# A change to a kernel

A Trainium2 kernel in raw Bass. Each change is traced through the code before it is run; then its result is given, and at the end why.

## The inputs

From the reference program:

~~~python
D_MODEL = 1024
BATCH = 1
SEQ = 512
DEPTH = 2
DEC_BATCH = 1
DEC_SEQ = 1024
PAST_LEN = 128
EPS = 1e-6
N_EVEN = (DEPTH + 1) // 2
N_ODD = DEPTH // 2
W_A = D_MODEL
S5_GROUP = 16
S5_GROUPS = W_A // S5_GROUP
S5_STATE = 64
MLA_HEADS = D_MODEL // 128
MLA_NOPE = 128
MLA_ROPE = 64
MLA_V = 128
W_B = MLA_HEADS * MLA_V
Q_LORA = (3 * D_MODEL) // 8
KV_LORA = D_MODEL // 4
ROPE_THETA = 10000.0
Q_BLOCK = 128
MLA_SCALE = (MLA_NOPE + MLA_ROPE) ** -0.5
W_C = D_MODEL
MLSTM_HEADS = 4
MLSTM_DH = W_C // MLSTM_HEADS
CONV_WIDTH = 3
CONV_PAD = CONV_WIDTH // 2
W_D = D_MODEL
GLA_HEADS = 4
GLA_DK_TOTAL = W_D // 2
GLA_DK = GLA_DK_TOTAL // GLA_HEADS
GLA_DV = W_D // GLA_HEADS
GATE_RANK = 16
GATE_TAU = 16.0
CHUNK = 64
EVEN_SPLITS = (W_A, W_A, Q_LORA, KV_LORA, MLA_ROPE, W_B)
IN_EVEN = sum(EVEN_SPLITS)
ODD_SPLITS = (W_C, W_C, W_C, W_C, 4 * MLSTM_HEADS, GLA_DK_TOTAL, GLA_DK_TOTAL, W_D, W_D, 2 * GATE_RANK)
IN_ODD = sum(ODD_SPLITS)
F32 = jnp.float32
~~~

The reference program's inputs, by name, type and shape:

~~~text
x_prompt: float32 [1, 512, 1024]
x_sample: float32 [1, 1024, 1024]
pre_norm: float32 [2, 1024]
post_norm: float32 [2, 1024]
e_w_in: float32 [1, 1024, 3776]
e_lam_re: float32 [1, 2, 64, 64]
e_lam_im: float32 [1, 2, 64, 64]
e_log_dt: float32 [1, 2, 64]
e_b_re: float32 [1, 2, 64, 64, 16]
e_b_im: float32 [1, 2, 64, 64, 16]
e_c_re: float32 [1, 2, 64, 16, 64]
e_c_im: float32 [1, 2, 64, 16, 64]
e_d_skip: float32 [1, 1024]
e_w_glu: float32 [1, 1024, 1024]
e_q_norm: float32 [1, 384]
e_w_uq: float32 [1, 384, 1536]
e_kv_norm: float32 [1, 256]
e_w_ukv: float32 [1, 256, 2048]
e_w_out: float32 [1, 2048, 1024]
o_w_in: float32 [1, 1024, 7216]
o_conv_w: float32 [1, 3, 1024]
o_conv_b: float32 [1, 1024]
o_w_q: float32 [1, 4, 256, 256]
o_w_k: float32 [1, 4, 256, 256]
o_gate_b: float32 [1, 16]
o_c_norm: float32 [1, 1024]
o_w_gate2: float32 [1, 2, 16, 512]
o_gate2_b: float32 [1, 2, 512]
o_d_norm: float32 [1, 1024]
o_w_out: float32 [1, 2048, 1024]
~~~

## The kernel

This version passes the check below. Parts that the changes do not touch are left out, as marked.

~~~python
from contextlib import ExitStack
import math
import numpy as np
import concourse.bass as bass
from concourse import mybir
F32 = mybir.dt.float32
F32R = mybir.dt.float32r
ALU = mybir.AluOpType
ACT = mybir.ActivationFunctionType
AX_X = mybir.AxisListType.X
P = 128
D = 1024
KT = D // P
LP, LS = 512, 1024
T = LP + LS
# ... lines 16 to 21 left out
QL, KVL, ROPE = 384, 256, 64
CW = QL + KVL + ROPE
HEADS, NOPE, VD = 8, 128, 128
MLA_SCALE = (NOPE + ROPE) ** -0.5
G5, GC, ST = 64, 16, 64
CH = 8
NCS, NCP = LS // CH, LP // CH
IN_ODD = 7216
O_U, O_V, O_O, O_Z, O_G, O_Q, O_K, O_VD, O_ZD, O_LR = 0, 1024, 2048, 3072, 4096, 4112, 4624, 5136, 6160, 7184
MH, MD = 4, 256
# ... lines 32 to 37 left out
class Stage:
# ... lines 39 to 56 left out
    def sb(self, name, shape, dt=F32):
        return self.ctx.enter_context(self.nc.sbuf_tensor(f"{self.tag}_{name}", shape, dt))
    def ps(self, name, shape):
        return self.ctx.enter_context(self.nc.psum_tensor(f"{self.tag}_{name}", shape, F32))
    def sem(self, name):
        self.sems.append(self.ctx.enter_context(self.nc.semaphore(f"{self.tag}_{name}")))
        return self.sems[-1]
    def block(self):
        return self.nc.Block()
def token_rows(x, t0, i):
    if i < LP // P:
        src = x.rearrange("(n t) c -> t n c", t=CH)
# ... lines 69 to 105 left out
class AttentionStart:
    KC = 5
# ... lines 108 to 115 left out
def even_front(nc, d, after):
# ... lines 117 to 119 left out
    NC = NCS + NCP
# ... lines 121 to 146 left out
    with Stage(nc, "ef") as s:
# ... lines 148 to 191 left out
        ring = [s.ps(f"ring{k}", [P, 512]) for k in range(3)]
# ... lines 193 to 197 left out
        after.bank = pb
# ... lines 199 to 216 left out
        with s.block() as block:
            @block.sync
            def _(sp):
                def x_load(i):
                    if i >= 4:
                        sp.wait_ge(tp_done, i - 3)
                    src = token_rows(d["x_prompt"] if i < LP // P else d["x_sample"], 0, i)
# ... lines 224 to 256 left out
                def lag_load(b):
# ... lines 258 to 260 left out
                    for t in range(CH):
                        at = (CH - 1 - t) * GC
# ... lines 263 to 351 left out
            def _(act):
                def w_hi(k):
# ... lines 354 to 359 left out
                    act.activation(a, b, ACT.Copy).then_inc(whi_done, 1)
# ... lines 361 to 368 left out
                def h_hi(i):
                    act.wait_ge(hf_done, 2 * (i + 1))
                    act.activation(hhi[:, :, i * P:(i + 1) * P], hf[i % 2].rearrange("p (k t) -> p k t", k=KT), ACT.Copy).then_inc(hi_done, 1)
                def store(x):
                    n = place[x]
                    src = stage[n % 4]
                    act.wait_ge(evac_done, n + 1)
                    if x[0] == "y":
                        b, g = divmod(x[1], 2)
                        to = d["gt"][b // 2 * P:(b // 2 + 1) * P, :].rearrange("p (b j g n) -> p b g j n", b=2, j=2, g=2)[:, b % 2, g]
                        act.dma_start(to, src[:, 0:2 * NC].rearrange("p (j n) -> p j n", j=2)).then_inc(out_done[n % 4], 16)
# ... lines 380 to 382 left out
                    if kind == "u":
                        to = d["uc"][k * P:(k + 1) * P, :].rearrange("(t c) (g n) -> (c g) t n", c=GC, g=8)
                        to = to[:, :, 0:NCP] if c == 0 else to[:, 4 * (c - 1):4 * c, NCP:NC]
                        act.dma_start(to, src[:, :].rearrange("p (t n) -> p t n", t=8 if c == 0 else 4)).then_inc(out_done[n % 4], 16)
                        return
                    to, first = {"za": (d["za"], 8), "zb": (d["zb"], 16), "c": (d["q2"], 24), "kr": (d["q2"], 24), "ks": (d["q2"], 24)}[kind]
                    act.dma_start(to[(k - first) * P:(k - first + 1) * P, c * 512:(c + 1) * 512], src[:, :]).then_inc(out_done[n % 4], 16)
                def block_diag(b):
# ... lines 391 to 393 left out
                    for h in range(2):
                        r = slice(64 * h, 64 * h + 64)
                        for x, sign in enumerate((1.0, -1.0)):
                            one = bp[r, x, 0, 0, TC - GC:TC]
                            both = bass.AP(one.tensor, one.offset, [one.ap[0], (TC + GC, 2), (TC, 2), (1, GC)])
                            act.activation(bbd[b % 2][r, x, :, :, h * GC:(h + 1) * GC], both, ACT.Copy, scale=sign).then_inc(bbd_done, 1)
                def turn_copy(b):
                    act.wait_ge(tn_done, 2 * (b + 1))
                    for dr, c0, to in ((0, NCP, 0), (1, 0, NCS)):
                        act.activation(tn[:, :, dr, :, to:to + NCP], tn[:, :, dr, :, c0:c0 + NCP], ACT.Copy).then_inc(tc_done, 1)
                def evac(x):
# ... lines 405 to 410 left out
                    else:
                        act.wait_ge(grp_done, x[1] + 1)
                        func = ACT.Silu if tiles[order[x[1]][0]][0] in ("za", "zb") else ACT.Copy
                        act.activation(stage[n % 4][:, :], ring[x[1] % 3][:, :], func).then_inc(evac_done, 1)
                    if n:
                        store(outs[n - 1])
                def lag_copy(b):
# ... lines 418 to 420 left out
                    for to, at in ((slice(0, 7), slice(TC, 2 * TC - GC)), (slice(8, 15), slice(GC, TC))):
                        act.activation(rows[:, :, to, :].rearrange("p j l c -> p j (l c)"),
                                       pk[0:2 * GC, :].rearrange("p (j n) -> p j n", j=2)[:, :, at], ACT.Copy).then_inc(row_copy, 1)
# ... lines 424 to 464 left out
                for b in range(NB + 1):
                    first = LEAD + b * PER
                    if b < NB:
                        for j in range(2):
# ... lines 469 to 471 left out
                            act.activation(btr[j].rearrange("p x n -> p (x n)"), pb[j], ACT.Copy).then_inc(btr_done, 1)
# ... lines 473 to 485 left out
                for k in range(KT):
                    done = catch_up(NG - 5 + k // 2, done)
                    act.wait_ge(after.first_in[k], 16)
                    act.activation(grouped(after.whi[:, k:k + 1, :]), by_group(after.wraw[:, k:k + 1, :]), ACT.Copy).then_inc(after.whi_done, 1)
                    act.wait_ge(after.raw_in[k % 4], 16 * (k // 4 + 1))
                    act.activation(after.ghi[:, k, :], after.raw[k % 4][:, :], ACT.Copy).then_inc(after.ghi_done, 1)
# ... lines 492 to 496 left out
            def _(dve):
# ... lines 498 to 506 left out
                def scale(i):
# ... lines 508 to 637 left out
                def turns(b):
# ... lines 639 to 641 left out
                    for dr in range(2):
                        at = slice(NCP, NC) if dr == 0 else slice(0, NCS)
# ... lines 644 to 698 left out
                def unrotate(b):
# ... lines 700 to 704 left out
                    for to, x, y in ((o[0], 0, 0), (o[1], 1, 0), (tt_[0], 1, 1), (tt_[1], 0, 1)):
                        tt(to, z[x], c[y], ALU.mult).then_inc(po_mul, 1)
# ... lines 707 to 731 left out
            def _(pe):
# ... lines 733 to 791 left out
                def chunk_out(b):
# ... lines 793 to 797 left out
                    for j in range(2):
# ... lines 799 to 801 left out
                        for x in range(2):
                            for dr in range(2):
                                at = GC * (1 - dr)
                                for g in range(2):
# ... lines 806 to 808 left out
                                    mm = pe.matmul(out[g], cp[b % 2][r, x, dr, j, at:at + TC], h, start=False, stop=end, skip_group_check=True)
# ... lines 810 to 851 left out
def glu(nc, d, start, after):
    NW, NG, KC = D // W256, 6, 5
# ... lines 854 to 857 left out
    with Stage(nc, "gl") as s:
# ... lines 859 to 872 left out
        ring = [s.ps(f"ring{k}", [P, 512]) for k in range(4)]
# ... lines 874 to 889 left out
        def cut(c):
            return slice(c * 512, (c + 1) * 512)
        def made(t, h):
            return KT + 2 * (t - 1) + h + 1 if t else KT
        with s.block() as block:
            @block.sync
            def _(sp):
# ... lines 897 to 899 left out
                def latents(i):
                    if i >= 2:
                        sp.wait_ge(cf_out[i % 2], 16)
                    sp.dma_start(cf[i % 2][:, :, :], d["q2"][0:KC * P, cut(chunk[i])].rearrange("(k p) t -> p k t", p=P)).then_inc(cf_in[i % 2], 16)
# ... lines 904 to 923 left out
                for g in range(4, TG):
# ... lines 925 to 929 left out
                    if g - 5 in NORM:
                        i = NORM.index(g - 5)
                        sp.wait_ge(cn_done, KC * (i + 1))
                        sp.dma_start(d["q2"][0:KC * P, cut(chunk[i])].rearrange("(k p) t -> p k t", p=P), cf[i % 2][:, :, :]).then_inc(cf_out[i % 2], 16)
                        if i == 0:
                            latents(2)
                    if g == TG - 2:
                        sp.wait_ge(grp_done, 3 * NG)
                        sp.wait_ge(w_ready, made(2, 1))
                        for u, done in enumerate((after.first_in, after.second_in)):
                            sp.wait_ge(cf_out[u], 16)
                            sp.dma_start(after.cf[u][:, :, :], d["q2"][0:KC * P, cut(chunk[u])].rearrange("(k p) t -> p k t", p=P)).then_inc(done, 16)
# ... lines 942 to 958 left out
            def _(act):
                def w_high(t):
# ... lines 961 to 965 left out
                    for h in range(2):
                        n = slice(h * P, (h + 1) * P)
                        act.activation(grouped(whi[u][:, :, n]), by_group(wraw[u][:, :, n]), ACT.Copy).then_inc(whi_done, 1)
                def high(i):
# ... lines 970 to 972 left out
                    act.activation(ghi[c][:, k, :], raw[i % 4][:, :], ACT.Copy).then_inc(ghi_done, 1)
# ... lines 974 to 981 left out
                def gate(g):
# ... lines 983 to 985 left out
                    act.activation(sg[g % 2][:, :], start.bank[g] if g < 2 else ring[g % 4][:, :], ACT.Sigmoid).then_inc(sg_done, 1)
# ... lines 987 to 1012 left out
            def _(dve):
# ... lines 1014 to 1018 left out
                def normed(i):
                    a = acc[i % 2]
                    for x, n in enumerate((QL, KVL)):
                        dve.wait_ge(ss_mm, 2 * i + x + 1)
                        dve.tensor_scalar(a[:, cut(x)], a[:, cut(x)], 1.0 / n, EPS, ALU.mult, ALU.add).then_inc(ms_done, 1)
                def scaled(i):
# ... lines 1025 to 1029 left out
                    for k in range(KC):
                        dve.scalar_tensor_tensor(cf[i % 2][:, k, :], cf[i % 2][:, k, :], gcol[:, k:k + 1], a[:, cut(int(k >= 3))],
# ... lines 1032 to 1045 left out
            def _(pe):
                def squares(i):
# ... lines 1048 to 1052 left out
                    for x, ks in enumerate((range(3), range(3, KC))):
                        for k in ks:
                            mm = pe.matmul(acc[i % 2][:, cut(x)], ones[:, :], sq[:, k, :], start=(k == ks[0]), stop=(k == ks[-1]))
# ... lines 1056 to 1063 left out
                for j in range(1, 3):
                    gh, gl = ghi[chunk[j]], glo[chunk[j]]
                    for f in range(KT):
                        pe.wait_ge(glo_done, j * KT + f + 1)
                        for h in range(2):
                            out, wc = ring[(2 * j + h) % 4][:, :], slice(h * P, (h + 1) * P)
# ... lines 1070 to 1074 left out
                for g in range(NG, TG):
# ... lines 1076 to 1082 left out
                    for f in range(KT):
                        pe.matmul(ring[g % 4][:, :], whi[u][:, f, wc], ghi[c][:, f, :], start=(f == 0), stop=False)
                        pe.matmul(ring[g % 4][:, :], whi[u][:, f, wc], glo[c][:, f, :], start=False, stop=False)
                        mm = pe.matmul(ring[g % 4][:, :], wlo[u][:, f, wc], ghi[c][:, f, :], start=False,
                                       stop=(f == KT - 1))
                    mm.then_inc(grp_done, 1)
def attention(nc, d, ahead, start):
    KC = 5
# ... lines 1091 to 1112 left out
        elif r in (9, 10) and h + 1 < HEADS:
            out = [("q", h + 1, r - 8)]
        return out
    opening = [("k", 0, 1), ("q", 0, 1), ("r", 0, 1), ("k", 0, 2), ("q", 0, 2), ("r", 0, 2)]
# ... lines 1117 to 1126 stand in the diff
            ring_items += [("t", n - 2, g) for g in range(parts(n - 2))]
        if n < STEPS:
            ring_items += fillers(n)
            proj += fillers(n)
    slot = {x: i for i, x in enumerate(ring_items)}
    made = {x: i + 1 for i, x in enumerate(proj)}
    roped = {x: i for i, x in enumerate([x for x in opening if x[0] == "r"])}
    with Stage(nc, "at") as s:
        chi, clo = s.sb("chi", [P, KC, T], F32R), s.sb("clo", [P, KC, T], F32R)
# ... lines 1136 to 1140 left out
        st = [s.sb(f"st{u}", [P, 4]) for u in range(3)]
        qnh, qnl, qr, knh, knl, krh, krl = (s.sb(x, [P, T], F32R) for x in ("qnh", "qnl", "qr", "knh", "knl", "krh", "krl"))
        vh, vl = (s.sb(x, [P, NT, 2, VD], F32R) for x in ("vh", "vl"))
        hraw = s.sb("hraw", [P, KC, P])
        s.sb("gap", [P, 40])
        cf, pos, pos_in = start.cf, start.pos, start.pos_in
        with Stage(nc, "ap") as o_:
            o_.sb("latents", [P, 2, KC, 512])
# ... lines 1149 to 1156 stand in the diff
        pth, ptl = ([s.sb(f"{x}{u}", [P, LS // P, 2, P], F32R) for u in range(2)] for x in ("pth", "ptl"))
        sc = [s.ps(f"sc{u}", [P, LS]) for u in range(2)]
        ring = [s.ps(f"ring{u}", [P, 512]) for u in range(3)]
        o = s.ps("o", [P, 512])
        const_in, third_in, rope_set, over = (s.sem(x) for x in ("const_in", "third_in", "rope_set", "over"))
        kr_in, kr_mul, kr_done, kr_hi, kr_split = (s.sem(x) for x in ("kr_in", "kr_mul", "kr_done", "kr_hi", "kr_split"))
        chi_done, clo_done = s.sem("chi_done"), s.sem("clo_done")
# ... lines 1164 to 1171 stand in the diff
            s.sem(x) for x in ("sc_done", "mx_done", "nm_done", "exp_done", "rs_done", "pr_done", "tr_done", "hi_done",
                               "lo_done", "o_done", "y_done"))
# ... lines 1174 to 1181 stand in the diff
        def table(x, c):
            if c == 0:
                return rope[:, x, :].rearrange("p (t n) -> p t n", t=CH)[:, :, 0:NCP]
            return rope[:, x, (c - 1) * 512:c * 512].rearrange("p (t n) -> p t n", t=4)
        def by_position(x, c):
            return x.rearrange("p (t n) -> p t n", t=4 if c else CH)
        def target(x, hi):
# ... lines 1189 to 1191 left out
            return {"q": (qnl, qnh), "k": (knl, knh)}[kind][hi][:, cut(c)]
# ... lines 1193 to 1197 left out
        with s.block() as block:
            @block.sync
            def _(sp):
# ... lines 1201 to 1206 left out
                def value_weights(p):
# ... lines 1208 to 1210 left out
                    for j in range(2):
                        at = (2 * (2 * p + j) + 1) * P
                        sp.dma_start(vraw[:, :, j, :], wkv[:, :, at:at + P]).then_inc(vw_in, 16)
                def rope_weights(p):
# ... lines 1215 to 1222 stand in the diff
                    sp.dma_start(d["qr"][p * P:(p + 1) * P, cut(c)], r1[i % 2][:, :]).then_inc(rope_out[i % 2], 16)
                def query_rope(h):
# ... lines 1225 to 1232 stand in the diff
                def z_load(m):
                    rows, t = place(m)
                    if m >= 3:
# ... lines 1236 to 1246 left out
                sp.dma_start(cf[0][:, :, :], d["q2"][0:KC * P, cut(chunk[2])].rearrange("(k p) t -> p k t", p=P)).then_inc(third_in, 16)
# ... lines 1248 to 1262 left out
                for n in range(STEPS + 6):
# ... lines 1264 to 1274 left out
                    if n == STEPS - 6:
                        sp.wait_ge(pj_mm, len(made))
# ... lines 1277 to 1281 left out
            def _(pool):
                def head_low(h):
                    pool.wait_ge(hhi_done, h + 1)
                    if h:
                        pool.wait_ge(pj_mm, made["k", h - 1, 0])
                    pool.tensor_tensor(hlo[:, :, :], (hraw if h else start.hraw)[:, :, :], hhi[:, :, :].bitcast(F32), ALU.subtract).then_inc(hlo_done, 1)
                def value_low(p):
                    pool.wait_ge(vhi_done, p + 1)
                    if p:
                        pool.wait_ge(pj_mm, made["v", p - 1, 1])
                    pool.tensor_tensor(wlv[:, :, :, :], vraw[:, :, :, :], whv[:, :, :, :].bitcast(F32), ALU.subtract).then_inc(vlo_done, 1)
                def rope_low(p):
# ... lines 1294 to 1301 stand in the diff
                    pool.tensor_copy(krh[:, t], kr2[:, 0, t]).then_inc(kr_hi, 1)
                    pool.wait_ge(kr_hi, i + 1)
# ... lines 1304 to 1310 stand in the diff
                    pool.wait_ge(qr_hi, 2 * h + (1 if long else 2))
                    pool.tensor_tensor(qr[64:P, t], qrr[64:P, t], qr[64:P, t].bitcast(F32), ALU.subtract).then_inc(qr_done, 1)
                    pool.wait_ge(qr_done, 2 * h + (1 if long else 2))
                head_low(0)
# ... lines 1315 to 1333 left out
            def _(act):
                def first_high(x, k):
                    act.wait_ge(start.first_in, 16)
                    act.activation(chi[:, k, cut(chunk[0])], cf[0][:, k, :], ACT.Copy).then_inc(chi_done, 1)
                def latent_high(i):
                    act.wait_ge(third_in if i == 2 else start.second_in, 16)
                    act.activation(chi[:, :, cut(chunk[i])], cf[i % 2][:, :, :], ACT.Copy).then_inc(chi_done, 1)
                def head_high(h):
                    if h:
                        act.wait_ge(hw_in, 32 * h)
                        act.wait_ge(pj_mm, made["k", h - 1, 0])
                    else:
                        act.wait_ge(start.head_in, 32)
                    act.activation(hhi[:, :, :], (hraw if h else start.hraw)[:, :, :], ACT.Copy).then_inc(hhi_done, 1)
                def value_high(p):
                    act.wait_ge(vw_in, 32 * (p + 1))
                    if p:
# ... lines 1351 to 1360 stand in the diff
                    act.activation(target(x, True), ring[slot[x] % 3][:, :], ACT.Copy).then_inc(ph_done, 1)
                def exponent(n):
                    u, ln = n % 3, tile_of(n)[2][1]
                    act.wait_ge(nm_done, n + 1)
                    if n >= 3:
                        act.wait_ge(tr_done, before(n - 2))
                    act.activation(pr[u][:, 0:ln], sc[n % 2][:, 0:ln], ACT.Exp, bias=st[u][:, 1:2],
                                   scale=MLA_SCALE, accum_out=st[u][:, 2:3]).then_inc(exp_done, 1)
                def scaled(n):
                    u, ln = n % 3, tile_of(n)[2][1]
                    act.wait_ge(rs_done, n + 1)
                    act.activation(pr[u][:, 0:ln], pr[u][:, 0:ln], ACT.Copy, scale=st[u][:, 3:4]).then_inc(pr_done, 1)
                def turned_high(n, g):
# ... lines 1374 to 1377 left out
                    act.activation(pth[m % 2][:, 4 * g:4 * g + 4, n % 2, :],
                                   ring[slot["t", n, g] % 3][:, :].rearrange("p (c q) -> p c q", q=P), ACT.Copy).then_inc(hi_done, 1)
# ... lines 1380 to 1384 left out
                for x in opening[0:2]:
                    project_high(x)
                act.wait_ge(pos_in, 32)
                for x in range(2):
# ... lines 1389 to 1398 stand in the diff
                        project_high(x)
                act.wait_ge(over, 1)
                for n in range(STEPS + 2):
                    h, r = divmod(n, 12)
# ... lines 1403 to 1423 left out
            def _(dve):
                tt = dve.tensor_tensor
                def first_low(x, k):
                    t = cut(chunk[0])
                    dve.wait_ge(chi_done, x + 1)
                    tt(clo[:, k, t], cf[0][:, k, :], chi[:, k, t].bitcast(F32), ALU.subtract).then_inc(clo_done, 1)
                def latent_low(i):
                    t = cut(chunk[i])
                    dve.wait_ge(chi_done, i + 2)
                    tt(clo[:, :, t], cf[i % 2][:, :, :], chi[:, :, t].bitcast(F32), ALU.subtract).then_inc(clo_done, 1)
                def key_rope(i):
                    c = chunk[i]
                    t = cut(c)
                    dve.wait_ge(kr_in, 16)
                    for x in range(2):
                        tt(by_position(kr2[:, x, t], c), by_position(kr2[:, x, t], c), table(x, c), ALU.mult).then_inc(kr_mul, 1)
                    dve.wait_ge(kr_mul, 2 * (i + 1))
                    tt(kr2[:, 0, t], kr2[:, 0, t], kr2[:, 1, t], ALU.add).then_inc(kr_done, 1)
                def query_rope(x):
                    _, p, c = x
                    i = roped[x]
# ... lines 1445 to 1455 stand in the diff
                    dve.wait_ge(ph_done, made[x])
                    dve.wait_ge(*reader(x))
                    tt(target(x, False), ring[slot[x] % 3][:, :], target(x, True).bitcast(F32), ALU.subtract).then_inc(pl_done, 1)
                def peak(n):
                    b, ln = st[n % 3], tile_of(n)[2][1]
# ... lines 1461 to 1466 left out
                def inverse(n):
                    b = st[n % 3]
                    dve.wait_ge(exp_done, n + 1)
                    dve.reciprocal(b[:, 3:4], b[:, 2:3]).then_inc(rs_done, 1)
                def turned_low(n, g):
                    m = n // 2
                    dve.wait_ge(hi_done, before(n) + g + 1)
                    tt(ptl[m % 2][:, 4 * g:4 * g + 4, n % 2, :], ring[slot["t", n, g] % 3][:, :].rearrange("p (c q) -> p c q", q=P),
                       pth[m % 2][:, 4 * g:4 * g + 4, n % 2, :].bitcast(F32), ALU.subtract).then_inc(lo_done, 1)
                def gated(m):
                    dve.wait_ge(o_done, m + 1)
                    dve.wait_ge(z_in[m % 3], 16 * (m // 3 + 1))
# ... lines 1479 to 1484 stand in the diff
                for x in opening[0:2]:
                    project_low(x)
                dve.wait_ge(rope_set, 2)
                query_rope(opening[2])
                latent_low(2)
                dve.sem_inc(over, 1)
                for x in opening[3:]:
# ... lines 1492 to 1498 left out
                dve.wait_ge(rope_done, 12)
# ... lines 1500 to 1520 left out
            def _(pe):
                def free(x):
                    i = slot[x]
                    if i < 3:
                        return
                    was = ring_items[i - 3]
# ... lines 1527 to 1533 stand in the diff
                    for i, ((ah, al), (bh, bl)) in enumerate(pairs):
                        pe.matmul(out, ah, bh, start=(i == 0), stop=False)
                        pe.matmul(out, ah, bl, start=False, stop=False)
                        mm = pe.matmul(out, al, bh, start=False, stop=(i == len(pairs) - 1))
                    return mm
                def project(x):
                    kind, h, c = x
                    free(x)
                    out = ring[slot[x] % 3]
                    if kind == "v":
                        pe.wait_ge(vlo_done, h + 1)
                        pe.wait_ge(clo_done, {2: 1, 3: 1, 4: 3, 5: 3}.get(c, 4))
                        for b in range(2):
                            t = slice((2 * c + b) * P, (2 * c + b + 1) * P)
                            mm = sums(out[:, b * 256:(b + 1) * 256].rearrange("p (j v) -> p j v", j=2),
                                      [((chi[:, 3 + k, t], clo[:, 3 + k, t]), (whv[:, k, :, :], wlv[:, k, :, :])) for k in range(2)])
                    else:
                        pe.wait_ge(hlo_done, h + 1)
                        pe.wait_ge(clo_done, 1 if kind == "k" and c == chunk[0] else chunk.index(c) + 2)
                        ks = range(3) if kind == "q" else range(3, KC)
                        mm = sums(out[:, :], [((hhi[:, k, :], hlo[:, k, :]), (chi[:, k, cut(c)], clo[:, k, cut(c)])) for k in ks])
                    mm.then_inc(pj_mm, 1)
                def rope_group(x):
# ... lines 1557 to 1566 stand in the diff
                    q = slice(t * P, (t + 1) * P)
                    if c == 0:
                        if r == 0:
                            pe.wait_ge(pl_done, made["q", h, 1] if h else made["q", 0, 2])
                            pe.wait_ge(qr_done, 2 * h + 1)
                            pe.wait_ge(kr_split, 3)
                        elif r == 4:
                            pe.wait_ge(pl_done, made["q", h, 2])
                        elif r == 8:
                            pe.wait_ge(pl_done, made["k", h, 0])
# ... lines 1577 to 1579 left out
                    out, k = sc[n % 2][:, cut(c)], slice(t0 + c * 512, t0 + (c + 1) * 512)
# ... lines 1581 to 1583 left out
                    pe.matmul(out, qr[:, q], krh[:, k], start=False, stop=False)
                    mm = pe.matmul(out, qr[:, q], krl[:, k], start=False, stop=True)
                    if c == parts(n) - 1:
                        mm.then_inc(sc_done, 1)
                def turn(n, g):
                    if g == 0:
                        pe.wait_ge(pr_done, n + 1)
                    free(("t", n, g))
                    for c in range(4):
                        mm = pe.transpose(ring[slot["t", n, g] % 3][:, c * P:(c + 1) * P], pr[n % 3][:, (4 * g + c) * P:(4 * g + c + 1) * P], ident[:, :])
                    mm.then_inc(tr_done, 1)
                def values(m, half):
                    h, t, (t0, ln) = tile_of(2 * m)
                    nb = ln // P
                    if half == 0:
                        pe.wait_ge(lo_done, before(2 * m + 2))
                        if m % 6 == 0:
                            pe.wait_ge(pl_done, made["v", h // 2, 5])
                        elif m % 6 == 4:
                            pe.wait_ge(pl_done, made["v", h // 2, 1])
                        if m:
                            pe.wait_ge(y_done, m)
                    for c in range(half * nb // 2, (half + 1) * nb // 2):
                        for k, (a, b) in enumerate(((vh, pth), (vh, ptl), (vl, pth))):
# ... lines 1608 to 1611 left out
                for x in opening:
# ... lines 1613 to 1625 left out
class FirstPass:
    NT1 = 3
    KO = 2 * D // P
    def __init__(self, nc, outer, tag, w_out, yt, even):
# ... lines 1630 to 1634 left out
        with Stage(nc, tag) as s:
# ... lines 1636 to 1640 left out
            if not even:
                s.sb("gap", [P, 4 * D])
                self.whi.append(s.sb("whi1", [P, D], F32R))
                self.wlo.append(s.sb("wlo1", [P, D], F32R))
                self.raw.append(s.sb("raw2", [P, D]))
                self.xt.append(s.sb("xt1", [P, D]))
# ... lines 1647 to 1666 left out
    def high(self, act, i):
        act.wait_ge(self.raw_in[i % 3], 16 * (i // 3 + 1))
        act.activation(self.whi[i][:, :], self.raw[i % 3][:, :], ACT.Copy).then_inc(self.whi_done, 1)
        act.wait_ge(self.p_in[i % 4], 16 * (i // 4 + 1))
        act.activation(self.yhi[:, :, self.order[i], :], self.piece(i), ACT.Copy).then_inc(self.phi_done, 1)
# ... lines 1672 to 1718 left out
def out_projection(nc, d, tag, pre, post, segments, even, odd=None):
# ... lines 1720 to 1729 left out
    with Stage(nc, tag) as s:
# ... lines 1731 to 1733 left out
        if even:
# ... lines 1735 to 1737 left out
            pre.raw.append(s.sb("raw2", [P, D]))
            pre.xt.append(s.sb("xt1", [P, D]))
# ... lines 1740 to 1783 left out
        with s.block() as block:
            @block.sync
            def _(sp):
# ... lines 1787 to 1795 left out
                def residual(m):
# ... lines 1797 to 1799 left out
                    for part, src in tokens(x, m):
                        sp.dma_start(xt[m % 2][part, :], src).then_inc(x_in[m % 2], 16)
# ... lines 1802 to 1863 left out
            def _(act):
# ... lines 1865 to 1871 left out
                def h_hi(i):
                    act.wait_ge(odd.hf_done, 2 * (i + 1))
                    act.wait_ge(mm_done, total - 2 + i // 2)
                    act.activation(hhi[:, i, :, :], hx[i % 2][:, :].rearrange("p (k t) -> p k t", k=KT), ACT.Copy).then_inc(odd.hi_done, 1)
                def w_hi(k):
# ... lines 1877 to 1882 left out
                    act.activation(hwhi[k], hraw[k], ACT.Copy).then_inc(odd.whi_done, 1)
                for i in range(pre.made, KO):
                    pre.high(act, i)
                for x, out, m in segs:
# ... lines 1887 to 1894 left out
                    for part, to in tokens(out, m):
                        act.dma_start(to, xt[u][part, :]).then_inc(out_done[u], 16)
# ... lines 1897 to 1912 left out
            def _(dve):
                def scale(i):
                    st = hss[i % 2]
                    dve.wait_ge(odd.sq_done, i + 1)
                    dve.tensor_scalar(st[:, 1:2], st[:, 0:1], 1.0 / D, EPS, ALU.mult, ALU.add).then_inc(odd.ms_done, 1)
                    dve.wait_ge(odd.rt_done, i + 1)
                    dve.reciprocal(st[:, 3:4], st[:, 2:3]).then_inc(odd.rs_done, 1)
                    dve.wait_ge(odd.rs_done, i + 1)
                    dve.tensor_scalar(hx[i % 2][:, :], hx[i % 2][:, :], st[:, 3:4], None, ALU.mult).then_inc(odd.xn_done, 1)
# ... lines 1922 to 1935 left out
                for x, out, m in segs:
                    u = m % 2
                    st = ss[u]
                    dve.wait_ge(sq_done, m + 1)
                    dve.tensor_scalar(st[:, 1:2], st[:, 0:1], 1.0 / D, EPS, ALU.mult, ALU.add).then_inc(ms_done, 1)
                    dve.wait_ge(rt_done, m + 1)
                    dve.reciprocal(st[:, 3:4], st[:, 2:3]).then_inc(rs_done, 1)
# ... lines 1943 to 2017 left out
def odd_front(nc, d, start, cell):
# ... lines 2019 to 2055 left out
    def slot(n):
# ... lines 2057 to 2074 left out
    with Stage(nc, "of") as s:
# ... lines 2076 to 2094 left out
        sb_ = s.sb("sb", [P, NT, GV])
# ... lines 2096 to 2105 left out
        st = [small[:, 108 + 4 * u:112 + 4 * u] for u in range(2)]
# ... lines 2107 to 2127 left out
        ring = [s.ps(f"ring{k}", [P, 512]) for k in range(3)]
# ... lines 2129 to 2131 left out
        cell.bank = [pk[:, 0:512], pk[:, 512:1024], po[:, 0:512], po[:, 512:1024], pa[:, :]]
# ... lines 2133 to 2157 left out
        with s.block() as block:
            @block.sync
            def _(sp):
# ... lines 2161 to 2260 left out
                for dst, src in ((m_f, d["m_upto"]), (m_b, d["m_from"])):
                    sp.dma_start(dst[:, :], src[:, :]).then_inc(mask_in, 16)
# ... lines 2263 to 2322 left out
            def _(act):
                def w_hi(k):
# ... lines 2325 to 2330 left out
                    act.activation(whi[buf(k)], raw_of(k), ACT.Copy).then_inc(whi_done, 1)
# ... lines 2332 to 2339 left out
                def h_hi(i):
                    act.wait_ge(hf_done, 2 * (i + 1))
                    act.activation(hhi[i // 4][:, :, i % 4 * P:(i % 4 + 1) * P], hf[i % 2].rearrange("p (k t) -> p k t", k=KT), ACT.Copy).then_inc(hi_done, 1)
                def store(i):
# ... lines 2344 to 2347 left out
                    src = stage[i % 4]
                    act.wait_ge(evac_done, i + 1)
                    name, j = tiles[k]
                    if kind == "t":
                        col = (0 if name == "vd" else D) + j * P
                        to = d["tmo"][c * 512:(c + 1) * 512, col:col + P].rearrange("(i p) f -> p i f", p=P)
                        act.dma_start(to, src[:, :].rearrange("p (i f) -> p i f", i=4)).then_inc(out_done[i % 4], 16)
                        return
                    row = (GH + j if name == "k" else j) * P
                    act.dma_start(d[home[name]][row:row + P, c * 512:(c + 1) * 512], src[:, :]).then_inc(out_done[i % 4], 16)
                def evac(x):
# ... lines 2359 to 2371 left out
                    act.activation(stage[i % 4][:, :], ring[i % 3][:, :] if i else start.first, func, scale=GK ** -0.5 if name == "q" else 1.0).then_inc(evac_done, 1)
# ... lines 2373 to 2389 left out
                def log_gate(h, a):
                    act.wait_ge(abs_done, 6 * h + 3 * a + 3)
                    act.activation(e[:, :], e[:, :], ACT.Exp, scale=-1.0).then_inc(e_done, 1)
                    act.wait_ge(e_done, 2 * h + a + 1)
                    act.activation(e[:, :], e[:, :], ACT.Ln, bias=1.0).then_inc(l_done, 1)
                def decays(h, a):
# ... lines 2396 to 2405 left out
                    for i, src in enumerate((chunks(x)[:, :, end], chunks(e[:, :])[:, :, end], chunks(x)[:, :, mid])):
                        act.activation(dc[:, a, i, :], src, ACT.Exp, scale=1 / 16).then_inc(dc_done, 1)
# ... lines 2408 to 2427 left out
                def state_out(h, m):
# ... lines 2429 to 2433 left out
                    to = sf[m % 2] if a == 0 else sb_[:, nx, :]
                    act.activation(to, state[g % 2][:, :], ACT.Copy, scale=dc[:, a, 2, nx:nx + 1]).then_inc(dec_done, 1)
                def sums(h, n):
                    g = h * NT + n
                    u = g % 2
                    act.wait_ge(o_mm, g + 1)
                    if g >= 2:
                        act.wait_ge(y_mm, g - 1)
                    act.activation(y[u][:, :], ob[u][:, 0:GV], ACT.Square, accum_out=st[u][:, 0:1]).then_inc(osq_done, 1)
                    act.wait_ge(oms_done, g + 1)
                    act.activation(st[u][:, 2:3], st[u][:, 1:2], ACT.Sqrt).then_inc(ort_done, 1)
                    act.wait_ge(ors_done, g + 1)
                    act.activation(y[u][:, :], ob[u][:, 0:GV], ACT.Copy, scale=st[u][:, 3:4]).then_inc(y_done, 1)
# ... lines 2447 to 2512 left out
            def _(dve):
# ... lines 2514 to 2517 left out
                def scale(i):
# ... lines 2519 to 2848 left out
def mlstm(nc, d, ahead, start):
# ... lines 2850 to 2869 left out
    ring_items, np_, ns_ = [], 0, 0
# ... lines 2871 to 2892 left out
    slot = {x: i for i, x in enumerate(ring_items)}
# ... lines 2894 to 2897 left out
    with Stage(nc, "mh") as s:
# ... lines 2899 to 2910 left out
        st = small[:, 576:624].rearrange("p (a n) -> p a n", a=4)
# ... lines 2912 to 2920 left out
        ring = [s.ps(f"ring{u}", [P, 512]) for u in range(4)]
# ... lines 2922 to 2943 left out
        with s.block() as block:
# ... lines 2945 to 3073 left out
            def _(act):
# ... lines 3075 to 3082 left out
                def evac(h, g):
# ... lines 3084 to 3088 left out
                    act.activation((kh if qk else qh)[:, m, c * 512:(c + 1) * 512], bank(h, g), ACT.Copy,
                                   scale=MD ** -0.5 if qk else 1.0).then_inc(eh_done, 1)
                def exps(k):
# ... lines 3092 to 3097 left out
                    to, cf, cb = ew[k % 3], cs[:, h, 0, n, 0:1], cs[:, h, 0, n, 1:2]
# ... lines 3099 to 3163 left out
            def _(dve):
                def low(h, g):
# ... lines 3166 to 3170 left out
                    src = bank(h, g)
# ... lines 3172 to 3267 left out
            def _(pe):
                def free(item):
                    i = slot[item]
                    if i < 4:
                        return
                    kind, *x = ring_items[i - 4]
                    if kind == "p":
                        pe.wait_ge(el_done, 12 * x[0] + x[1] + 1)
                    elif kind == "s":
                        pe.wait_ge(p_done, done_p[tuple(x)])
                    else:
                        pe.wait_ge(yt_done, 2 * (x[0] + 1))
# ... lines 3280 to 3304 left out
                def products(g):
# ... lines 3306 to 3313 left out
                    for dr, js in ((0, range(0, i + 1)), (1, range(i, nb))):
                        at = (i + 1) * P if dr == 0 else i * P
# ... lines 3316 to 3469 left out
~~~

## The check

Each version is built for the chip and then run in the instruction-level simulator with its race detector on. The run must end, and the outputs must be finite and agree with the reference within bounds. A version can fail by a data race, a semaphore race, a deadlock, NaN or inf, wrong values, a read of memory that it has not written, or a refusal by the build. The simulator fills memory that was never written with NaN and refuses most reads of bytes that still belong to an earlier tile.

## Change 1, to the kernel above

~~~diff
--- before.py
+++ after.py
@@ -1117,10 +1117,8 @@
     opening += [("v", 0, 2), ("v", 0, 3), ("v", 0, 4), ("v", 0, 5), ("r", 0, 0)] + [("r", p, c) for p in range(1, 4) for c in (1, 2, 0)]
     ring_items, proj = [], []
     for x in opening:
-        if x[0] == "r":
-            ring_items += [x + (0,), x + (1,)]
-        else:
-            ring_items.append(x)
+        ring_items.append(x)
+        if x[0] != "r":
             proj.append(x)
     for n in range(STEPS + 6):
         if 2 <= n < STEPS + 2:
@@ -1149,8 +1147,8 @@
             kr2 = o_.sb("kr2", [P, 2, T])
             rope = o_.sb("rope", [P, 2, LS])
             r1, r2 = ([o_.sb(f"{x}{u}", [P, 512]) for u in range(2)] for x in ("r1", "r2"))
-            rraw = [o_.sb(f"rraw{u}", [P, 2, 3, P]) for u in range(2)]
-            rhi, rlo = ([o_.sb(f"{x}{u}", [P, 2, 3, P], F32R) for u in range(2)] for x in ("rhi", "rlo"))
+            rraw = [o_.sb(f"rraw{u}", [P, 3, P]) for u in range(2)]
+            rhi, rlo = ([o_.sb(f"{x}{u}", [P, 3, P], F32R) for u in range(2)] for x in ("rhi", "rlo"))
         qrr = s.sb("qrr", [P, T])
         zb, y = ([s.sb(f"{x}{u}", [P, 256]) for u in range(3)] for x in ("zb", "y"))
         pr = [s.sb(f"pr{u}", [P, LS]) for u in range(3)]
@@ -1164,8 +1162,8 @@
         hw_in, hhi_done, hlo_done, vw_in, vhi_done, vlo_done, rhi_done, rlo_done = (
             s.sem(x) for x in ("hw_in", "hhi_done", "hlo_done", "vw_in", "vhi_done", "vlo_done", "rhi_done", "rlo_done"))
         rw_in = [s.sem(f"rw_in{u}") for u in range(2)]
-        pj_mm, ph_done, pl_done, rope_mm, rope_mul, rope_done = (
-            s.sem(x) for x in ("pj_mm", "ph_done", "pl_done", "rope_mm", "rope_mul", "rope_done"))
+        pj_mm, ph_done, pl_done, rope_mm, sign_set, swap_done, rope_mul, rope_done = (
+            s.sem(x) for x in ("pj_mm", "ph_done", "pl_done", "rope_mm", "sign_set", "swap_done", "rope_mul", "rope_done"))
         rope_out = [s.sem(f"rope_out{u}") for u in range(2)]
         qr_in, qr_hi, qr_done = s.sem("qr_in"), s.sem("qr_hi"), s.sem("qr_done")
         sc_done, mx_done, nm_done, exp_done, rs_done, pr_done, tr_done, hi_done, lo_done, o_done, y_done = (
@@ -1174,8 +1172,8 @@
         z_in = [s.sem(f"z_in{u}") for u in range(3)]
         y_out = [s.sem(f"y_out{u}") for u in range(3)]
         wn = d["w_uq_nope"].rearrange("(k p) n -> p k n", p=P)
-        wr = d["w_uq_rope"].rearrange("(k p) n -> p k n", p=P)
-        wsw = d["w_uq_swap"].rearrange("(k p) n -> p k n", p=P)
+        wr = d["w_uq_rope"].rearrange("(k p) (q a x i) -> q x a p k i", p=P, a=2, x=2, i=32)
+        sign = st[0][:, 0:1]
         wkv = d["e_w_ukv"].rearrange("(k p) n -> p k n", p=P)
         def cut(c):
             return slice(c * 512, (c + 1) * 512)
@@ -1215,8 +1213,10 @@
                     if p >= 2:
                         sp.wait_ge(rhi_done, p - 1)
                         sp.wait_ge(rlo_done, p - 1)
-                    for x, src in enumerate((wr, wsw)):
-                        sp.dma_start(rraw[p % 2][:, x, :, :], src[:, :, p * P:(p + 1) * P]).then_inc(rw_in[p % 2], 16)
+                    for x in range(2):
+                        for a in range(2):
+                            at = 64 * x + 32 * a
+                            sp.dma_start(rraw[p % 2][:, :, at:at + 32], wr[p, x, a]).then_inc(rw_in[p % 2], 16)
                 def rope_store(p, c):
                     i = roped["r", p, c]
                     sp.wait_ge(rope_done, i + 1)
@@ -1225,8 +1225,10 @@
                     if h:
                         sp.wait_ge(qr_hi, 2 * h)
                         sp.wait_ge(qr_done, 2 * h)
-                    for a in range(2):
-                        sp.dma_start(qrr[64 * a:64 * a + 64, :], d["qr"][h * ROPE:(h + 1) * ROPE, :]).then_inc(qr_in, 16)
+                    for x in range(2):
+                        at = h // 2 * P + 64 * x + 32 * (h % 2)
+                        for a in range(2):
+                            sp.dma_start(qrr[64 * a + 32 * x:64 * a + 32 * x + 32, :], d["qr"][at:at + 32, :]).then_inc(qr_in, 16)
                 def place(m):
                     h, t, _ = tile_of(2 * m)
                     return slice(h * P, (h + 1) * P), slice(t * P, (t + 2) * P)
@@ -1294,8 +1296,8 @@
                     u = p % 2
                     pool.wait_ge(rhi_done, p + 1)
                     if p >= 2:
-                        pool.wait_ge(rope_mm, 6 * (p - 1))
-                    pool.tensor_tensor(rlo[u][:, :, :, :], rraw[u][:, :, :, :], rhi[u][:, :, :, :].bitcast(F32), ALU.subtract).then_inc(rlo_done, 1)
+                        pool.wait_ge(rope_mm, 3 * (p - 1))
+                    pool.tensor_tensor(rlo[u][:, :, :], rraw[u][:, :, :], rhi[u][:, :, :].bitcast(F32), ALU.subtract).then_inc(rlo_done, 1)
                 def key_split(i):
                     t = cut(chunk[i])
                     pool.wait_ge(kr_done, i + 1)
@@ -1304,7 +1306,7 @@
                     pool.tensor_tensor(krl[:, t], kr2[:, 0, t], krh[:, t].bitcast(F32), ALU.subtract).then_inc(kr_split, 1)
                 def query_split(h, long):
                     t = slice(LP, T) if long else slice(0, LP)
-                    pool.wait_ge(qr_in, 32 * (h + 1))
+                    pool.wait_ge(qr_in, 64 * (h + 1))
                     if h:
                         pool.wait_ge(sc_done, 12 * h - (4 if long else 0))
                     pool.tensor_copy(qr[:, t], qrr[:, t]).then_inc(qr_hi, 1)
@@ -1351,10 +1353,18 @@
                         act.wait_ge(pj_mm, made["v", p - 1, 1])
                     act.activation(whv[:, :, :, :], vraw[:, :, :, :], ACT.Copy).then_inc(vhi_done, 1)
                 def rope_high(p):
-                    act.wait_ge(rw_in[p % 2], 32 * (p // 2 + 1))
+                    act.wait_ge(rw_in[p % 2], 64 * (p // 2 + 1))
                     if p >= 2:
-                        act.wait_ge(rope_mm, 6 * (p - 1))
-                    act.activation(rhi[p % 2][:, :, :, :], rraw[p % 2][:, :, :, :], ACT.Copy).then_inc(rhi_done, 1)
+                        act.wait_ge(rope_mm, 3 * (p - 1))
+                    act.activation(rhi[p % 2][:, :, :], rraw[p % 2][:, :, :], ACT.Copy).then_inc(rhi_done, 1)
+                def rope_swap(x):
+                    i = roped[x]
+                    act.wait_ge(rope_mm, i + 1)
+                    if i >= 2:
+                        act.wait_ge(rope_done, i - 1)
+                    for a in range(2):
+                        of, to = slice(64 * (1 - a), 64 * (2 - a)), slice(64 * a, 64 * (a + 1))
+                        act.activation(r2[i % 2][to, :], ring[slot[x] % 3][of, :], ACT.Copy, scale=sign[of, :]).then_inc(swap_done, 1)
                 def project_high(x):
                     act.wait_ge(pj_mm, made[x])
                     act.wait_ge(*reader(x))
@@ -1389,10 +1399,13 @@
                     act.activation(rope[:, x, :].rearrange("p (t n) -> p n t", t=CH), pos[:, x, :].rearrange("p (n t) -> p n t", t=CH), ACT.Copy
                                    ).then_inc(rope_set, 1)
                 value_high(0)
+                act.wait_ge(sign_set, 3)
+                rope_swap(opening[2])
                 rope_high(1)
                 latent_high(2)
-                for x in opening[2:]:
+                for x in opening[3:]:
                     if x[0] == "r":
+                        rope_swap(x)
                         if x[1] in (0, 1) and x[2] == 0:
                             rope_high(x[1] + 2)
                     else:
@@ -1445,11 +1458,11 @@
                     u = i % 2
                     if i >= 2:
                         dve.wait_ge(rope_out[u], 16 * (i // 2))
-                    for b, to in enumerate((r1[u], r2[u])):
-                        dve.wait_ge(rope_mm, 2 * i + b + 1)
-                        if i >= 2:
-                            dve.wait_ge(rope_done, i - 1)
-                        tt(by_position(to[:, :], c), by_position(ring[slot[x + (b,)] % 3][:, :], c), table(b, c), ALU.mult).then_inc(rope_mul, 1)
+                    dve.wait_ge(swap_done, 2 * i + 2)
+                    if i >= 2:
+                        dve.wait_ge(rope_done, i - 1)
+                    tt(by_position(r1[u][:, :], c), by_position(ring[slot[x] % 3][:, :], c), table(0, c), ALU.mult).then_inc(rope_mul, 1)
+                    tt(by_position(r2[u][:, :], c), by_position(r2[u][:, :], c), table(1, c), ALU.mult).then_inc(rope_mul, 1)
                     dve.wait_ge(rope_mul, 2 * i + 2)
                     tt(r1[u][:, :], r1[u][:, :], r2[u][:, :], ALU.add).then_inc(rope_done, 1)
                 def project_low(x):
@@ -1479,6 +1492,10 @@
                     if m >= 3:
                         dve.wait_ge(y_out[m % 3], 16 * (m // 3))
                     tt(y[m % 3][:, :], o[:, 0:256], zb[m % 3][:, :], ALU.mult).then_inc(y_done, 1)
+                dve.memset(sign, 1.0).then_inc(sign_set, 1)
+                dve.wait_ge(sign_set, 1)
+                for a in (0, 96):
+                    dve.memset(sign[a:a + 32, :], -1.0).then_inc(sign_set, 1)
                 first_low(0, slice(3, KC))
                 first_low(1, slice(0, 3))
                 latent_low(1)
@@ -1527,7 +1544,7 @@
                     if was[0] == "t":
                         pe.wait_ge(lo_done, before(was[1]) + was[2] + 1)
                     elif was[0] == "r":
-                        pe.wait_ge(rope_mul, 2 * roped[was[:3]] + was[3] + 1)
+                        pe.wait_ge(rope_mul, 2 * roped[was] + 1)
                     else:
                         pe.wait_ge(pl_done, made[was])
                 def sums(out, pairs):
@@ -1557,10 +1574,9 @@
                     _, p, c = x
                     pe.wait_ge(rlo_done, p + 1)
                     pe.wait_ge(clo_done, chunk.index(c) + 2)
-                    for b in range(2):
-                        free(x + (b,))
-                        sums(ring[slot[x + (b,)] % 3][:, :],
-                             [((rhi[p % 2][:, b, k, :], rlo[p % 2][:, b, k, :]), (chi[:, k, cut(c)], clo[:, k, cut(c)])) for k in range(3)]).then_inc(rope_mm, 1)
+                    free(x)
+                    sums(ring[slot[x] % 3][:, :],
+                         [((rhi[p % 2][:, k, :], rlo[p % 2][:, k, :]), (chi[:, k, cut(c)], clo[:, k, cut(c)])) for k in range(3)]).then_inc(rope_mm, 1)
                 def scores(n, c):
                     h, t, (t0, ln) = tile_of(n)
                     r = n % 12
~~~

### Trace

1. Hunks in order.
- The opening's ring items drop from two per "r" to one, so `slot` and `ring_items` shift.
- `rraw`, `rhi`, `rlo` go from [P,2,3,P] to [P,3,P].
- Semaphores `sign_set` and `swap_done` are new.
- `wr` becomes a six-axis view, `wsw` goes, and `sign` is column 0 of `st[0]`.
- `rope_weights` issues four DMAs per p, and `query_rope` on sync issues four per head.
- Pool thresholds become 3*(p-1) and 64*(h+1).
- `rope_high` waits for 64s and 3s, and `rope_swap` is new on ACT, called once early and then inside the loop.
- The vector `query_rope` multiplies r1 from the ring and r2 in place.
- Three memsets build `sign`.
- `free` waits on 2*roped+1, and `rope_group` makes one product.

2. Weight layout. The view `"(k p) (q a x i) -> q x a p k i"` has column 128q+64a+32x+i, where a is the head of the pair and x the half of its 64. Four DMAs put wr[p,x,a], shape [128,3,32], at columns 64x+32a. For p=0: x=0,a=0 takes source 0..31 to 0..31; x=0,a=1 takes 64..95 to 32..63; x=1,a=0 takes 32..63 to 64..95; x=1,a=1 takes 96..127 to 96..127. All 128 columns of each k are written, so `rope_high` reads no hole. PSUM partition is then 64x+32a+i.

3. Do the query loads undo this order? For h=3, at = 128+64x+32. Rows 160..191 (x=0) go to `qrr[64a+32x]` = 0 and 64, and rows 224..255 (x=1) go to 32 and 96. Each 64-row copy holds half 0 then half 1, the order `krh` had before. Head 3 is pair 1, a=1, which matches step 2. The rows stay inside block p, the same 128 rows that one `rope_store` writes, so whichever store wait guarded the block still covers them. That call site is in left-out lines.

4. Signs. `sign` is +1, with -1 on 0..31 and 96..127. For a=0, r2[0:64] takes ring[64:128] times sign[64:128], that is + on 0..31 and - on 32..63. For a=1, r2[64:128] takes ring[0:64] times sign[0:64], that is - on 64..95 and + on 96..127. The rotation needs minus on half 0 (partitions 0..63) and plus on half 1. So the table must carry -,+,-,+ by 32-blocks, as the old per-head layout would if the signed sine sits in the table. The products are then -,-,+,+, which is right. With an unsigned table, where the swap weights carry the sign, the result would be wrong. The table's content is not printed. The pattern alternates with the head, which makes sense only for a signed table, so the evidence favours correctness. Apart from the sign, both tables must also repeat every 32 partitions, which the paired heads and the rotation's two halves imply.

5. Are the operands legal? The ACT input is PSUM fp32, 64 partitions from 64 or 0, the output is SBUF from 0 or 64, and `scale=sign[of, :]` starts where the input starts. The activation computes func(scale*in) with a [P,1] pointer scale. Memsets at partitions 0 and 96 of 32 rows start on quadrants. The r2 multiply runs in place over identical patterns. Nothing here is refused by a stated rule.

6. Ring bank ordering for item i. PE writes and increments `rope_mm` to i+1. ACT waits for i+1, reads twice, and raises `swap_done` to 2i+2. DVE waits for 2i+2, then reads the same bank, so ACT and DVE never share it. The r1 multiply raises `rope_mul` to 2i+1, and `free` waits exactly for `2 * roped[was] + 1`. At i=0 that is 1; at i=11 it is 23. ACT's read precedes DVE's by the semaphore, so the PE rewrite follows both. The second multiply does not touch PSUM.

7. r2 reuse. ACT writes `r2[i % 2]` for i>=2 after `rope_done` reaches i-1, which is the add of item i-2. At i=2 that is 1; at i=11 it is 10. DVE's own multiply follows `swap_done`, and its add follows `rope_mul` 2i+2. r1 keeps its wait on `rope_out`, so the DMA has read it before the rewrite.

8. Counts. `rw_in` gets 4*16 per load, so 64*(p//2+1): 64 for p=0,1 and 128 for p=2,3. Reloading needs `rhi_done` and `rlo_done` at p-1, so loads of one slot do not mix. `rope_high(2)` waits for `rope_mm` 3, all of p=0, and p=3 waits for 6. `qr_in` gets 64 per head; the next head's loads wait for `qr_hi` and `qr_done` at 2h, hence after the earlier 64 were consumed.

9. Sign bytes. The first memset is awaited through `sign_set` 1 before the two partial ones, and ACT waits for 3. Later `peak` owns `st[0]`. DVE has passed `swap_done` 24 in its twelfth `query_rope` before any `peak`, and all twelve "r" items are in `opening`, so the overwrite is ordered. Could `st[0]` lie on a live buffer of `start`? It is allocated in `s` just before `qnh`, which the opening also writes early. The exact address lies behind left-out lines, and nothing printed puts `pos` or `cf` there.

10. Deadlock, first trips. ACT does k01, q01, `value_high(0)`, then waits for `rope_mm` 1. PE needs `rlo_done` 1 and `clo_done` 2, neither of which rests on `rope_high(1)` or `latent_high(2)`. `rope_high(0)` would stand in left-out lines before this. DVE reaches `query_rope(opening[2])` after two project_lows and `rope_set`, and gets `swap_done` 2. Then `latent_high(2)` frees `latent_low(2)`, and `over` rises. In the loop all three engines walk `opening` in one order: r02 in slot 5 waits for `rope_mul` 1 of r01 in slot 2, which is reached.

11. Middle trip. ACT swaps r00 (i=2), then `rope_high(2)`, then r11 (i=3). This blocks only if sync held weights(2) behind a store with i>=3. Likewise weights(3) must not be behind i>=6. The sync sequence is in left-out lines. A store per p followed by weights(p+2) has i<=2 and i<=5 and passes. This is a residual doubt, not a finding.

12. Memory. The overlay shrinks: `rraw`, `rhi`, `rlo` fall from 18432 to 9216 bytes and stand last, so `kr2`, `rope`, `r1`, `r2` do not move. The overlay ends at 20480+12288+8192+8192+9216 = 58368, inside its old extent. Later tensors in `s` start at the same place as before.

13. Weighing. No printed line gives a race, a bad count or an unwritten read. The riskiest new access is ACT's read of the ring bank beside DVE's, closed by `dve.wait_ge(swap_done, 2 * i + 2)`. The remaining doubts are the unseen sine table sign and the sync order. The forecast is that the version passes.

Verdict before the run: it passes the check (chance of passing: 83 in 100).

### Result

The version passed the check. It also gave the right result on a Trainium2 chip.

## Why change 1 passed

A near version failed with a data race:

~~~text
PsumBankConflict: PSUM bank conflict (core 0): DVE READ(at_ring2) and the earlier Activation READ(at_ring2) both use PSUM bank 6, partitions 0-31, and nothing orders them: the earlier instruction is Activation instruction #586 and engine DVE is only synchronized with Activation instructions through #583.
Prior Instruction I-9269 : ACT Activation out=[dt.float32@ap_r20_set+32768:[[512, 64], [1, 512]]] in=[dt.float32@at_ring2_set:[[512, 64], [1, 512]], 0, dt.float32@at_st0_set:[[4, 64], [1, 1]], 0] func=ActivationFunctionType.Copy  update:S[at_swap_done]++1
[cut]
~~~

From that version to this one:

~~~diff
--- before.py
+++ after.py
@@ -1459,9 +1459,8 @@
                     if i >= 2:
                         dve.wait_ge(rope_out[u], 16 * (i // 2))
-                    dve.wait_ge(rope_mm, i + 1)
+                    dve.wait_ge(swap_done, 2 * i + 2)
                     if i >= 2:
                         dve.wait_ge(rope_done, i - 1)
                     tt(by_position(r1[u][:, :], c), by_position(ring[slot[x] % 3][:, :], c), table(0, c), ALU.mult).then_inc(rope_mul, 1)
-                    dve.wait_ge(swap_done, 2 * i + 2)
                     tt(by_position(r2[u][:, :], c), by_position(r2[u][:, :], c), table(1, c), ALU.mult).then_inc(rope_mul, 1)
                     dve.wait_ge(rope_mul, 2 * i + 2)
@@ -1547,5 +1546,4 @@
                     elif was[0] == "r":
                         pe.wait_ge(rope_mul, 2 * roped[was] + 1)
-                        pe.wait_ge(swap_done, 2 * roped[was] + 2)
                     else:
                         pe.wait_ge(pl_done, made[was])
~~~

The easiest place to break is the shared read of one PSUM bank. `rope_swap` has ACT read `ring[slot[x] % 3]` twice, and the vector `query_rope` reads the same bank for r1. The kernel's `dve.wait_ge(swap_done, 2 * i + 2)` stands before that read, so both ACT reads of item i have completed. PE's rewrite then waits for `2 * roped[was] + 1` of `rope_mul`. That increment comes from the r1 multiply, which itself followed both swaps, so this one wait covers ACT too.

The near version waited only for `rope_mm` i+1 before the r1 multiply and took `swap_done` afterwards. The message names that pair: a DVE READ of `at_ring2` and the earlier Activation READ I-9269, instruction #586, with DVE synchronized only through #583. Its output at `ap_r20_set+32768` and its update of `at_swap_done` mark the second copy of `rope_swap`. The item is likely r01, in slot 2. Its added wait in `free` held back only PE, so it could not order ACT against DVE.

The deciding rule comes from the message and from the Trainium skill's PSUM page: two engines must not use one bank and quadrant at once, reads against reads included. On the chip that page reports an error and mostly wrong data for colliding readers; the near version on a chip was not run.

The trace in hindsight. Step 6 decided it: it put DVE's read after both ACT reads through `swap_done` 2i+2, and showed that `free` then needs only 2i+1, which is 1 at i=0 and 23 at i=11. Step 4 guessed that the unprinted sine table is signed; correct outputs settle that. Step 9 left the address of `st[0]` open, step 10 placed `rope_high(0)` in left-out lines, and step 11 left the sync order of stores and weight loads open. The pass shows no fault from any of them in the simulator, and the chip run gave the right result. Step 12's total recounts to 58368 bytes.

To carry over. When a change gives a PSUM bank a second reader on another engine, check that a semaphore orders the two reads, and that the wait freeing the bank for PE follows both of them.
